# A change to a kernel

A Trainium2 kernel in raw Bass. Each change is traced through the code before it is run; then its result is given, and at the end why.

## The inputs

From the reference program:

~~~python
D_MODEL = 1024
BATCH = 1
SEQ = 256
DEPTH = 2
GRID_W = 64
CTX_LEN = 256
N_MIXERS = 4
N_MOD = 9
BLOCK_Q = 128
ROPE_BASE = 10000.0
EPS = 1e-6
NEG_INF = -1e30
D_FF = 2816
GQA_HEADS = 16
GQA_KV_HEADS = 4
GQA_HEAD_DIM = 64
GQA_WINDOW = 128
DIFF_HEADS = 8
DIFF_HEAD_DIM = 64
HGRN_HEADS = 8
HGRN_KEY_DIM = 128
HGRN_VAL_DIM = D_MODEL // HGRN_HEADS
HGRN_CHUNK = 64
MLA_HEADS = 16
MLA_Q_LORA = 256
MLA_KV_LORA = 256
MLA_NOPE = 64
MLA_ROPE = 32
MLA_V_DIM = 64
RET_HEADS = 4
RET_DK = 128
RET_DV = 128
RET_CHUNK = 128
RET_THETA = 10000.0
DIL_HEADS = 8
DIL_DH = 64
DIL_PATTERNS = ((128, 1), (512, 4), (2048, 16))
DIL_BLOCK = 128
ROPE_THETA = 500000.0
ROT_DIM = DIL_DH // 4
GLA_HEADS = 4
GLA_DK = (D_MODEL // 2) // GLA_HEADS
GLA_DV = D_MODEL // GLA_HEADS
GLA_LOWRANK = 16
GLA_TAU = 16.0
GLA_CHUNK = 64
FFN_HIDDEN = 2816
EVEN_IN = sum(EVEN_SIZES)
EVEN_MIX = RET_HEADS * RET_DV + DIL_HEADS * DIL_DH
GLA_IN = sum(GLA_SIZES)
GLA_MIX = GLA_HEADS * GLA_DV
def setup_inputs(seed=0):
    out = dict(first_inputs(seed))
    for name, value in second_inputs(seed + 1).items():
        if name != "x":
            out[name + "_2"] = value
    return out
def setup_inputs(seed=0):
    import zlib
    import numpy as np
    out = dict(_drawn_inputs(seed))
    spreads = {}
    factors = {'gqa_sinks': 8.0, 'diff_subln_w': 2.794, 'gla_b_a_2': 2.782}
    for name, (base, spread) in spreads.items():
        noise = np.random.default_rng([zlib.crc32(name.encode()), seed]).standard_normal(out[name].shape)
        drawn = base * np.exp(spread * noise) if base else spread * noise
        out[name] = jnp.asarray(drawn.astype(out[name].dtype))
    for name, factor in factors.items():
        out[name] = (out[name] * factor).astype(out[name].dtype)
    return out
~~~

## The kernel

This version passes the check below. Parts that the changes do not touch are left out, as marked.

~~~python
import math
from contextlib import ExitStack
import numpy as np
import concourse.bass as bass
from concourse import mybir
F32 = mybir.dt.float32
F32R = mybir.dt.float32r
U32 = mybir.dt.uint32
ACTF = mybir.ActivationFunctionType
ALU = mybir.AluOpType
AX = mybir.AxisListType
P = 128
S = 256
D = 1024
DT = D // P
FF = 2816
FT = FF // P
# ... lines 18 to 22 left out
H_GQA, KV_GQA, HD = 16, 4, 64
# ... lines 24 to 26 left out
H_GLA, GLA_DV, GLA_C, GLA_R = 4, 256, 64, 16
ADA_FIRST = 20
# ... lines 29 to 56 left out
    for kind in ("axial", "ret", "dil"):
# ... lines 58 to 87 left out
COL_AT = dict(zip(COLS, np.cumsum([0] + list(COLS.values()))[:-1].tolist()))
N_COLS = sum(COLS.values())
class Gemm:
    def __init__(self, kind, iters, k, t, src, rhs=None, ready=None, dst=None, gate=None, hid0=0, i0=0, ada=None, scale=None):
        self.scale = scale
        self.side = {}
        self.tiles_at = None
        self.mix = None
        self.kind, self.iters, self.k, self.t, self.src, self.rhs, self.ready = kind, iters, k, t, src, rhs, ready
        self.dst, self.gate, self.hid0, self.i0 = dst, gate, hid0, i0
        self.ada = ada
        self.order = [("w", b) for b in range(4)]
        self.down = kind == "res" and k == FT
        if self.down:
            self.order = [("w", b) for b in range(12)]
        self.n = len(self.order)
# ... lines 104 to 109 stand in the diff
    ctx = ExitStack()
    with ctx:
        def sem(name):
            return ctx.enter_context(nc.semaphore(name))
# ... lines 114 to 121 stand in the diff
        mods = sb("mods", [P, 2 * ADA_TILES, 2])
        scaleA = sb("scaleA", [P, 2, 3, DT, 2])
        gates = sb("gates", [P, 2, 3, DT, 2])
        halves = sb("halves", [P, 2, DT])
        cols = sb("cols", [P, N_COLS])
        csil = sb("csil", [P, DT, 2])
        c_all = sb("c_all", [P, 2, D])
        a_rows = sb("a_rows", [P, 2, D])
        a_prod = sb("a_prod", [P, D], mybir.dt.bfloat16)
        a_acc = sb("a_acc", [P, 4, 2])
        f_acc = sb("f_acc", [P, 12, 2])
        ones_d = sb("ones_d", [P, P])
        ones_e = sb("ones_e", [P, P])
        ones_1 = sb("ones_1", [P, P])
        ident = sb("ident", [P, P])
        sq = sb("sq", [P, 2, 2 * S])
        rstd = sb("rstd", [P, 2 * S])
        tn = sb("tn", [P, 2, 2 * S])
        sg = sb("sg", [P, 2, 2 * S])
        hf = tn
        eps = sb("eps", [P, 1])
        token = sb("token", [P, 16])
        root_seed = sb("root_seed", [P, 1])
        def arena(*specs):
            stack = ExitStack()
            got = [sb(n, s, d, stack) for n, s, d in specs]
# ... lines 148 to 154 stand in the diff
            ("g_proj", [P, 12, 2 * S], F32), ("g_ks", [P, 2, 2 * S], F32), ("g_vn", [P, 4, KV_GQA, HD], F32),
            ("g_mask", [P, 2, P], F32), ("g_maskr", [P, 2, P], F32R), ("g_identr", [P, P], F32R),
            ("g_swap", [P, P], F32), ("g_rt", [P, 2, 2 * S], F32), ("g_rc", [P, 2, 2 * S], F32),
            ("g_nsink", [P, 16], F32), *rope_t("g"),
            ("g_p", [P, 2, 2, 512], F32), ("g_pt", [P, 2, 2, 512], F32), ("g_max", [P, 2, 4], F32),
            ("g_nm", [P, 2, 4], F32), ("g_es", [P, 24, 4], F32), ("g_sum", [P, 2, 4], F32), ("g_den", [P, 2, 4], F32))
        (d_q, d_kv, d_vn, d_o, d_ss, d_lam, d_lw, d_cos, d_sin, d_rot, d_p, d_pt, d_small) = arena(
            ("d_q", [P, 8, S], F32), ("d_kv", [P, 16, 2 * S], F32), ("d_vn", [P, 4, 1024], F32),
            ("d_o", [P, 2, 1024], F32), ("d_ss", [P, 16], F32), ("d_lam", [64, 4], F32), ("d_lw", [P, 16], F32),
            *rope_t("d"), ("d_p", [P, 2, 2, 512], F32), ("d_pt", [P, 2, 512], F32), ("d_small", [P, 16, 8], F32))
        (r_proj, r_vn, r_vm, r_o, l_o, r_mask, r_dmask, r_sm, r_cos, r_sin, r_rot, l_cos, l_sin, l_rot, l_s, l_pt, l_small) = arena(
# ... lines 166 to 169 left out
        (a_proj, a_vn, a_kn, a_o, a_la, a_zm, a_b, a_el, a_st, a_sm, a_sum, a_mask, a_low, a_w2, a_ba, a_vm,
         a_wr, a_wh, a_wl) = arena(
# ... lines 172 to 179 left out
        psum = ctx.enter_context(nc.psum_tensor("bank", [P, 8, 512], F32))
        bank = [psum[:, i, :] for i in range(8)]
# ... lines 182 to 197 left out
        piece_done = sem("piece_done")
        act_bank = sem("act_bank")
        dve_bank = sem("dve_bank")
        res_done = sem("res_done")
        hid_high = sem("hid_high")
        hid_low = sem("hid_low")
        sq_ready = sem("sq_ready")
        sq_sum = sem("sq_sum")
        n_root = sem("n_root")
        n_mul = sem("n_mul")
# ... lines 208 to 213 stand in the diff
        arena_free = sem("arena_free")
        out_done = sem("out_done")
# ... lines 216 to 227 stand in the diff
                state["r0"] += 4 * g.iters
            else:
                state["e0"] += g.iters
            if g.ada is not None:
                state["a0"] += g.iters
            gemms.append(g)
# ... lines 234 to 244 stand in the diff
            n["defer"] = mode == "split" and shift is None and n["last"] is not None
            n["mul0"] = state["mul"]
            state["norms"] += 1
            state["split"] += DT if mode == "split" else 0
            state["mul"] += 0 if n["defer"] else DT
            if n["last"]:
                n["last"].norm = n
            steps.append(("norm", n))
            return n
# ... lines 254 to 256 left out
        def plain_norm(name, l, mode="split"):
            at = COL_AT[name] + DT * l
            return norm(S, lambda k, half: cols[:, at + k:at + k + 1], None, mode)
        def at(name, d):
            return A[name][bass.ds(d, 1), :, :, :].rearrange("o p k n -> (o p) k n")
        def ffn(n, t, gate, wg, wu, wd, ada=((KH, None),)):
            ready, hid0, i0 = (lambda k: (n_low, n["h0"] + k + 1)), state["hid"], 0
            for iters, tile in ada:
                def src(i, kind, b, i0=i0):
                    return at((wg, wu)[b % 2], i * 2 + (2 * i0 + b // 2))
                add(Gemm("up", iters, DT, t, src, x_scaled if n["defer"] else x_in, ready, hid0=hid0, i0=i0, ada=tile,
                         scale=n if n["defer"] else None))
# ... lines 269 to 275 left out
        def proj(n, w, iters, t, dst, col0=0, groups=None, side=None):
            src = (lambda i, _, b: at(w, i * 4 + (col0 // P + b))) if groups is None else (
                lambda i, _, b: at(w, groups[i] * 4 + col0 // P + b))
            g = add(Gemm("proj", iters, DT, t, src,
                            x_scaled if n["defer"] else x_in, lambda k: (n_low, n["h0"] + k + 1), dst=dst,
                            scale=n if n["defer"] else None))
            g.tiles_at, g.side = groups, side or {}
            return g
        def tile_of(g, i, b):
            return g.tiles_at[i] * 4 + b if g.tiles_at else i * 4 + b
# ... lines 286 to 289 left out
        def out_proj(w, t, ready, gate):
            return add(Gemm("res", 2, DT, t, lambda i, _, b: at(w, i * 4 + b),
                            x_in, ready, gate=gate))
# ... lines 293 to 333 left out
        last = (2 * ADA_TILES - A2) // 4
# ... lines 335 to 366 left out
        def d_bank(g, b):
            return (b // 3 if g.down else b) % 2
# ... lines 369 to 371 left out
        G_JOBS = [(p, t) for p in range(H_GQA // 2) for t in range(3)]
# ... lines 373 to 440 left out
        rs = {n: sem("ret_" + n) for n in ("sq", "og", "var", "root", "on", "high", "silu", "vc")}
        lam_prod, lam_sum, lam_exp = sem("lam_prod"), sem("lam_sum"), sem("lam_exp")
        gs = {n: sem("gla_" + n) for n in ("wsplit", "low", "lowc", "z", "znabs", "ln", "la", "b", "bs", "eb", "qt", "kt", "bd", "el",
# ... lines 444 to 447 left out
        for kind, what in steps:
# ... lines 449 to 467 left out
        def _(sp):
            sp.dma_start(c_all[:, :, :], A["c_all"]).then_inc(call_loaded, 16)
            for c in range(8):
# ... lines 471 to 473 left out
                if c == 3:
                    for j in range(3):
                        sp.dma_start(raw[:, j, :, :], gemms[0].src(0, "w", j)).then_inc(raw_ready[j], 16)
            for g in gemms:
                def load(i):
                    for j, (kind, b) in enumerate(g.order):
                        if g is gemms[0] and isinstance(i, int) and i == 0 and j < 3:
                            continue
                        if g.p0 > 0 or not isinstance(i, int):
                            sp.wait_ge(split_done, i * g.n + (g.p0 + j - 3))
                        sp.dma_start(raw[:, j % 4, 0:g.depth(j), :], g.src(i, kind, b)).then_inc(raw_ready[j % 4], 16)
# ... lines 485 to 495 left out
        def _(pool):
# ... lines 497 to 500 left out
            def load_tables(m):
                pool.wait_ge(arena_free, turn_before_mix[m])
                for dst, name in consts[m]:
# ... lines 504 to 506 left out
                    else:
                        src = A[name]
                        d = dst[tuple([slice(None)] * len(dst.shape))]
                        pool.dma_start(d, src).then_inc(tables, 16)
            def cosines(m, n):
                src, tile, _, cos, _ = ropes[m][n]
# ... lines 513 to 517 left out
                nc.gpsimd.tensor_tensor(rope_cos[m][:, n % 2, :].rearrange("p (e n) -> p e n", e=2), src[:, tile:tile + 2, 0:S],
                                        cos[:, :].rearrange("p (o n) -> p o n", o=1).to_broadcast([P, 2, S]),
                                        ALU.mult).then_inc(cos_done[m], 1)
            def ada_load(g):
                if g is gemms[0]:
                    pool.wait_ge(f_rows, 2)
                for t in range(g.ada - ADA_FIRST, g.ada - ADA_FIRST + 4 * g.iters):
                    if t > 1:
                        pool.wait_ge(ada_sum, 2 * t)
                    pool.dma_start(a_rows[:, t % 2, :].rearrange("p (k n) -> p k n", k=DT), at("ada_t", t)).then_inc(ada_in[t % 2], 16)
            def gather_squares(n):
                t = n["t"]
                for k in range(1, DT - 1):
# ... lines 531 to 535 left out
                    nc.gpsimd.tensor_tensor(sq[:, 0, 0:t], sq[:, 0, 0:t], sq[:, 1, 0:t], ALU.add).then_inc(sq_sum, 2 if k == 1 else 1)
# ... lines 537 to 548 left out
        def _(pe):
            pe.wait_ge(setup_done, 1)
            pe.wait_ge(csil_ready, 1)
            def first_chunks(c0, c1):
                for c in range(c0, c1):
                    pe.wait_ge(f_in[F_IN[c][0]], F_IN[c][1])
                    for k in range(2 * (c % 4), 2 * (c % 4) + 2):
                        last = nc.tensor.matmul(bank[7 - 2 * (c // 4)][0:2, :], csil[:, k, :], f_nat[:, c // 4, k, :],
                                                start=k == 0, stop=k == DT - 1)
                    if c % 4 == 3:
                        last.then_inc(f_rows, 1)
            def first_turns():
                for h in range(2):
                    pe.wait_ge(f_copied, h + 1)
                    for c in range(4):
                        last = nc.tensor.matmul(bank[4][:, 8 * h + 2 * c:8 * h + 2 * c + 2], sg[0:2, h, c * P:(c + 1) * P], ident[0:2, 0:2],
# ... lines 565 to 575 stand in the diff
                d, part = (b // 3, b % 3) if g.down else (b, 0)
                final = part == 2 or not g.down
                if g.kind == "res":
                    if part == 0:
                        pe.wait_ge(res_done, 4 * i + (g.r0 + d + 1))
                else:
                    pe.wait_ge(dve_bank if a else act_bank, 2 * (g.e0 + i) + (1 + b // 2))
                for k in range(g.depth(j)):
                    if first and g.kind == "res" and d == 0:
                        pe.wait_ge(*g.ready(k + DT * part))
                    last = three(g, j, b, k, k == 0 and part == 0, k == g.depth(j) - 1 and final)
                last.then_inc(piece_done, 1)
            def fresh_pieces(g, group):
                for k in range(DT):
                    for n, (j, b) in enumerate(group):
                        if k == 0:
                            pe.wait_ge(split_done, g.p0 + j + 1)
                            pe.wait_ge(dve_bank if b % 2 else act_bank, 2 * g.e0 + (1 + b // 2))
# ... lines 594 to 596 left out
                        if k == DT - 1:
                            last.then_inc(piece_done, 1)
# ... lines 599 to 676 left out
            def rope_turn(m, n):
                src, tile, rot, _, _ = ropes[m][n]
# ... lines 679 to 698 left out
            def banks_free(g):
                pe.wait_ge(act_bank, 2 * (g.e0 + g.iters) + 2)
                pe.wait_ge(dve_bank, 2 * (g.e0 + g.iters) + 2)
                pe.wait_ge(res_done, g.r0 + 2)
# ... lines 703 to 710 left out
            def dil_step(n):
                if n < len(L_JOBS):
                    h, t = L_JOBS[n]
                    r0 = 64 * (h % 2)
# ... lines 715 to 748 left out
            def gqa_scores(s):
# ... lines 750 to 762 left out
                if t < 2:
                    for m in range(2):
                        c0 = P if t == 0 else 0
# ... lines 766 to 768 left out
            def gqa_turn(s):
                parts = 2 if G_JOBS[s][1] == 2 else 1
                pe.wait_ge(g_sem["scaled"], s + 1)
# ... lines 772 to 775 left out
                for m in range(2):
                    for c in range(4):
                        at = (c % 2) * 2 + c // 2 if parts == 2 else c
# ... lines 779 to 809 left out
            def diff_scores(s):
# ... lines 811 to 815 left out
                for m in range(2):
                    r0 = 64 * m
# ... lines 818 to 896 left out
            def gla_low():
# ... lines 898 to 902 left out
                last.then_inc(gs["low"], 1)
# ... lines 904 to 908 left out
            def gla_sums():
                pe.wait_ge(gs["la"], 1)
                for h in range(H_GLA):
                    for t in range(2):
                        c0 = (h % 2) * S + t * P
# ... lines 914 to 937 left out
            def gla_out(h):
# ... lines 939 to 944 left out
                for e in range(2):
# ... lines 946 to 949 left out
                    for n in range(1, 4):
                        c0 = e * 256 + n * 64
# ... lines 952 to 975 left out
            for kind, what in steps:
# ... lines 977 to 980 left out
                elif kind == "mix":
                    mixes[what]()
        @block.scalar
        def _(act):
            count = [0]
            def link(ins):
                count[0] += 1
                ins.then_inc(act_self, 1)
                act.wait_ge(act_self, count[0])
            act.wait_ge(in_loaded, 48)
            act.wait_ge(setup_done, 1)
            nc.scalar.activation(csil[:, :, :], csil[:, :, :], ACTF.Silu).then_inc(csil_ready, 1)
            act.wait_ge(call_loaded, 16)
            nc.scalar.activation(c_all[:, :, :], c_all[:, :, :], ACTF.Silu).then_inc(call_ready, 1)
            def high(g, i, j):
                q, b = i * g.n + (g.p0 + j), j % 4
                act.wait_ge(raw_ready[b], i * (4 * g.n) + (g.p0 // 4 + j // 4 + 1) * 16)
                if g.p0 + j > 3 or not isinstance(i, int) or i > 0:
                    act.wait_ge(piece_done, q - 3)
                nc.scalar.activation(WH[:, b, 0:g.depth(j), :], raw[:, b, 0:g.depth(j), :], ACTF.Copy).then_inc(h_done, 1)
            def body(g, i, after):
# ... lines 1002 to 1014 stand in the diff
                    if g.kind == "up" and b == 2:
                        hidden(g, i, 0)
                    done = g.norm and (b % 3 == 2 or not g.down)
                    if done and g.norm["defer"]:
                        scaled_high(g.norm, res_tile(g, i, b))
# ... lines 1020 to 1031 stand in the diff
                    act.wait_ge(v_turned[m], n + 1)
                    nc.scalar.activation(v_groups(m)[n][1], v_bank(m, n).rearrange("p (g n) -> p g n", g=4),
                                         ACTF.Copy).then_inc(v_stored[m], 1)
                elif what == "swap":
                    act.wait_ge(kswap, n + 1)
                    nc.scalar.activation(g_ks[:, n, :], bank[6 + n], ACTF.Copy).then_inc(kswap_stored, 1)
                elif what == "softplus":
                    act.wait_ge(gs["znabs"], 2)
                    link(nc.scalar.activation(a_la[:, :, :], a_la[:, :, :], ACTF.Exp))
                    nc.scalar.activation(a_la[:, :, :], a_la[:, :, :], ACTF.Ln, bias=ones_1[:, 0:1]).then_inc(gs["ln"], 1)
                elif what == "eb":
                    act.wait_ge(gs["bs"], 1)
                    nc.scalar.activation(a_eb[:, :, :], a_b[:, :, :], ACTF.Exp).then_inc(gs["eb"], 1)
                elif what == "en":
                    act.wait_ge(gs["bd"], 1)
                    nc.scalar.activation(a_el[:, :, :], a_el[:, :, :], ACTF.Exp).then_inc(gs["el"], 1)
                    nc.scalar.activation(a_en[:, :, :], a_b[:, :, :], ACTF.Exp, scale=-1.0).then_inc(gs["eb"], 1)
                elif what == "kturn":
                    for t in range(2):
                        act.wait_ge(gs["kturn"], t + 1)
                        nc.scalar.activation(a_kn[:, t, :], bank[4 + t][:, :], ACTF.Copy).then_inc(gs["kstore"], 1)
                elif what == "silu" and m == 3:
# ... lines 1054 to 1061 left out
            def gla_silu(h):
                gate = a_proj[:, 16 + 2 * h:18 + 2 * h, :]
                for e in range(2):
                    act.wait_ge(*evicted(last_proj[3], 16 + 2 * h + e))
                nc.scalar.activation(gate, gate, ACTF.Silu).then_inc(gs["silu"], 1)
            def scaled_high(n, k):
                act.wait_ge(res_done, x_ready(n, k))
                nc.scalar.activation(XH[:, k, S:2 * S], xT[:, k, 0:S], ACTF.Copy, scale=n["weight"](k, 0)).then_inc(n_high, 1)
# ... lines 1070 to 1074 left out
            def hidden(g, i, half):
                f = i * 2 + (2 * g.i0 + half)
                act.wait_ge(dve_bank, 2 * (g.e0 + i) + (3 + half))
                nc.scalar.activation(HH[:, bass.ds(f, 1), 0:g.t], hf[:, half:half + 1, 0:g.t], ACTF.Copy).then_inc(hid_high, 1)
# ... lines 1079 to 1096 left out
            def norm_act(n):
# ... lines 1098 to 1107 left out
                nc.scalar.activation(rstd[:, 0:t], bank[6][:, 0:t], ACTF.Sqrt, bias=eps[:, 0:1]).then_inc(n_root, 1)
                if n["mode"] != "split" or n["defer"]:
                    return
                if n["i"] == 0:
                    for b in range(3):
                        high(gemms[0], 0, b)
                    for h in range(2):
                        act.wait_ge(f_rows, h + 1)
                        nc.scalar.activation(sg[0:2, h, :], bank[7 - 2 * h][0:2, :], ACTF.Copy).then_inc(f_copied, 1)
# ... lines 1117 to 1127 left out
            def dil_step(n):
                if 1 <= n <= len(L_JOBS):
# ... lines 1130 to 1133 left out
                    nc.scalar.activation(l_pt[:, s % 2, :], bank[5][:, 0:S], ACTF.Copy).then_inc(l_sem["pt"], 1)
# ... lines 1135 to 1139 left out
                if o is not None:
                    act.wait_ge(l_sem["o_turned"], o + 1)
                    nc.scalar.activation(XH[:, 4 + o, 0:S], bank[7][:, 0:S], ACTF.Copy).then_inc(l_sem["o_high"], 1)
            def ret_silu(n):
                gate = r_proj[:, 12 + 2 * n:14 + 2 * n, :]
                for e in range(2):
                    act.wait_ge(*evicted(last_proj[2], 12 + 2 * n + e))
                nc.scalar.activation(gate, gate, ACTF.Silu).then_inc(rs["silu"], 1)
            def mix0():
                n = len(G_JOBS)
                for s in range(n + 4):
                    if s >= 6 and s % 3 == 0:
                        pair_high((s - 6) // 3)
                    if 2 <= s < n + 2:
# ... lines 1154 to 1156 left out
                        nc.scalar.activation(g_pt[:, s % 2, :, :], psum[:, 4:6, :], ACTF.Copy).then_inc(g_sem["pt"], 1)
                    if s < n:
                        logits, nm = gqa_logits(s), gqa_small(g_nm, s)
                        parts = 2 if G_JOBS[s][1] == 2 else 1
                        p = g_p[:, s % 2, :, :].rearrange("p m (t n) -> p m t n", t=parts)
                        act.wait_ge(g_sem["nm"], s + 1)
                        if s >= 2:
                            act.wait_ge(g_sem["turned"], s - 1)
                            act.wait_ge(g_sem["scaled"], s - 1)
                        for m in range(2):
                            for c in range(parts):
                                i = m * parts + c
                                last = nc.scalar.activation(p[:, m, c, :], logits[:, m, c, :], ACTF.Exp, bias=nm[:, i:i + 1],
                                                            scale=HD ** -0.5, accum_out=g_sum[:, s % 2, i:i + 1])
# ... lines 1171 to 1177 left out
            def mix1():
                n = len(D_JOBS)
                for s in range(n + 5):
# ... lines 1181 to 1185 left out
                    if s < n:
# ... lines 1187 to 1189 left out
                        for m in range(2):
                            last = nc.scalar.activation(d_p[:, s % 2, m, :], bank[2 * (s % 2) + m], ACTF.Exp, bias=d_small[:, s, m:m + 1],
                                                        scale=HD ** -0.5, accum_out=d_small[:, s, 2 + m:3 + m])
# ... lines 1193 to 1205 left out
                for i in range(4):
                    act.wait_ge(dif_turned, i + 1)
                    nc.scalar.activation(XH[:, 2 * i:2 * i + 2, 0:S], bank[i][:, :].rearrange("p (e n) -> p e n", e=2), ACTF.Copy,
                                         scale=d_lw[:, 0:1]).then_inc(dif_high, 1)
            def mix2():
# ... lines 1211 to 1213 left out
                for s in range(1, H_RET + 3):
# ... lines 1215 to 1222 left out
                    if 2 <= s <= H_RET + 1:
# ... lines 1224 to 1227 left out
                        nc.scalar.activation(tn[:, h % 2, 0:S], bank[6 + h % 2][:, 0:S], ACTF.Sqrt, bias=eps[:, 0:1]).then_inc(rs["root"], 1)
                    if s >= 3:
                        h = s - 3
                        act.wait_ge(rs["on"], h + 1)
                        nc.scalar.activation(XH[:, h, 0:S], r_o[:, h, :], ACTF.Copy).then_inc(rs["high"], 1)
            def mix3():
                gla_silu(3)
                nc.scalar.activation(root_seed[:, :], eps[:, :], ACTF.Sqrt)
                for s in range(1, H_GLA + 3):
# ... lines 1237 to 1242 left out
                    if 2 <= s <= H_GLA + 1:
# ... lines 1244 to 1247 left out
                        nc.scalar.activation(tn[:, h % 2, 0:S], bank[6 + h % 2][:, 0:S], ACTF.Sqrt, bias=eps[:, 0:1]).then_inc(gs["root"], 1)
                    if s >= 3:
                        h = s - 3
                        act.wait_ge(gs["on"], h + 1)
                        nc.scalar.activation(XH[:, 2 * h:2 * h + 2, 0:S], a_o[:, 2 * h:2 * h + 2, :], ACTF.Copy).then_inc(gs["high"], 1)
# ... lines 1253 to 1264 left out
            act.wait_ge(n_mul, state["mul"])
# ... lines 1266 to 1268 left out
        def _(dve):
            count = [0]
            def link(ins):
                count[0] += 1
                ins.then_inc(dve_self, 1)
                dve.wait_ge(dve_self, count[0])
            turns = [0]
            def release():
                turns[0] += 1
                nc.vector.memset(token[:, turns[0]:turns[0] + 1], 0.0).then_inc(arena_free, 1)
            nc.vector.memset(ones_d[:, :], 1.0 / D)
            nc.vector.memset(ones_1[:, :], 1.0)
            nc.vector.memset(eps[:, :], EPS).then_inc(hid_low, 2)
            nc.vector.memset(ones_e[:, :], 1.0 / P).then_inc(setup_done, 1)
            nc.vector.memset(halves[:, 0, :], 0.5).then_inc(dve_bank, 2)
            nc.vector.memset(halves[:, 1, :], 1.0).then_inc(res_done, 2)
            nc.vector.memset(token[:, 0:1], 0.0).then_inc(act_bank, 2)
            nc.vector.memset(a_acc[:, :, :], 0.0).then_inc(ada_sum, 2)
            def low(g, i, j):
                b = j % 4
                dve.wait_ge(h_done, i * g.n + (g.p0 + j + 1))
# ... lines 1290 to 1293 left out
            def first_dot(c):
# ... lines 1295 to 1298 left out
                for half in range(2):
                    if c or half:
                        dve.wait_ge(f_dot, 2 * c + half)
                    nc.vector.tensor_tensor_reduce(out=a_prod[:, :], in0=f_t[:, c, :], in1=c_all[:, half, :], scale=1.0, scalar=0.0,
                                                   op0=ALU.mult, op1=ALU.add, accum_out=f_acc[:, c, half:half + 1]).then_inc(f_dot, 1)
            def first_keep(c0, n):
                dve.wait_ge(f_dot, 2 * (c0 + n))
                bias = cols[:, ab + 8 + c0:ab + 8 + c0 + n].rearrange("p (n o) -> p n o", o=1).to_broadcast([P, n, 2])
                nc.vector.tensor_tensor(mods[:, 8 + c0:8 + c0 + n, :], f_acc[:, c0:c0 + n, :], bias, ALU.add).then_inc(ada_out, n // 4)
            def first():
# ... lines 1309 to 1327 left out
                nc.vector.memset(token[:, 15:16], 0.0).then_inc(ada_out, 2)
# ... lines 1329 to 1332 left out
            def ada_dot(g, i, b):
                dve.wait_ge(ada_in[b % 2], i * 32 + ((g.ada - ADA_FIRST) // 2 + b // 2 + 1) * 16)
                if b == 0:
                    dve.wait_ge(ada_out, i + g.a0)
                for half in range(2):
                    dve.wait_ge(ada_sum, i * 8 + (2 * (g.ada - ADA_FIRST + b) + half + 2))
                    nc.vector.tensor_tensor_reduce(out=a_prod[:, :], in0=a_rows[:, b % 2, :], in1=c_all[:, half, :], scale=1.0,
                                                          scalar=0.0, op0=ALU.mult, op1=ALU.add, accum_out=a_acc[:, b, half:half + 1]).then_inc(ada_sum, 1)
            def ada_keep(g, i):
                tile = i * 4 + g.ada
                dve.wait_ge(ada_sum, i * 8 + (2 * (g.ada - ADA_FIRST) + 10))
                bias = cols[:, bass.ds(tile + ab, 4)].rearrange("p (n o) -> p n o", o=1).to_broadcast([P, 4, 2])
                nc.vector.tensor_tensor(mods[:, bass.ds(tile, 4), :], a_acc[:, :, :], bias, ALU.add).then_inc(ada_out, 1)
            def derive(t0, t1):
                dve.wait_ge(ada_out, t1 // 4)
                for l in range(2):
                    for n in range(3):
                        m0 = l * ADA_TILES + 3 * n * DT
                        if t0 < m0 + 2 * DT <= t1:
                            w0 = COL_AT["norm_w"] + (3 * l + n) * DT
                            w = cols[:, w0:w0 + DT].rearrange("p (n o) -> p n o", o=1).to_broadcast([P, DT, 2])
                            link(nc.vector.scalar_tensor_tensor(out=scaleA[:, l, n], in0=mods[:, m0 + DT:m0 + 2 * DT, :], scalar=1.0,
                                                                in1=w, op0=ALU.add, op1=ALU.mult))
                        if t0 < m0 + 3 * DT <= t1:
                            link(nc.vector.tensor_scalar(gates[:, l, n], mods[:, m0 + 2 * DT:m0 + 3 * DT, :],
# ... lines 1358 to 1383 stand in the diff
                                              bank[b][:, 0:t].rearrange("p (o n) -> p o n", o=1)).then_inc(dve_bank, 1)
                    if g.kind == "res" and (b % 3 == 2 or not g.down):
# ... lines 1386 to 1392 stand in the diff
                            cs = slice(half * S, half * S + S)
                            x = xT[:, bass.ds(d, 1), cs]
                            last = nc.vector.scalar_tensor_tensor(
                                out=x, in0=src[:, cs].rearrange("p (o n) -> p o n", o=1), scalar=g.gate(d, half), in1=x,
                                op0=ALU.mult, op1=ALU.add)
                        last.then_inc(res_done, 1)
                        if g.norm and g.norm["defer"]:
                            scaled_low(g.norm, res_tile(g, i, b))
                    if g.kind == "up" and b == 2:
                        hidden_low(g, i, 0)
                    if four_on(g, i, j, after):
                        low(*four_on(g, i, j, after))
                    if g.kind == "up" and g.ada is not None:
                        ada_dot(g, i, b)
                    if g.kind == "up" and b == 3:
                        hidden_low(g, i, 1)
                    for what, n in g.side.get((i, j), []) if g.side else []:
                        if what == "rope":
                            rope(g.mix, n)
                        elif what == "dil":
# ... lines 1413 to 1423 left out
            def scaled_low(n, k):
                dve.wait_ge(n_high, n["h0"] + k + 1)
                nc.vector.scalar_tensor_tensor(out=XL[:, k, S:2 * S], in0=xT[:, k, 0:S], scalar=n["weight"](k, 0),
                                               in1=XH[:, k, S:2 * S].bitcast(F32), op0=ALU.mult, op1=ALU.subtract).then_inc(n_low, 1)
            def hidden_low(g, i, half):
                f = i * 2 + (2 * g.i0 + half)
                dve.wait_ge(hid_high, g.hid0 + f + 1)
                nc.vector.tensor_tensor(HL[:, bass.ds(f, 1), 0:g.t], hf[:, half:half + 1, 0:g.t],
                                        HH[:, bass.ds(f, 1), 0:g.t].bitcast(F32), ALU.subtract).then_inc(hid_low, 1)
# ... lines 1433 to 1446 left out
            def norm_dve(n):
                t, i0 = n["t"], DT * n["i"]
# ... lines 1449 to 1455 left out
                def scaled(k):
                    if n["mode"] == "split" and k >= 2:
                        dve.wait_ge(n_low, n["h0"] + k - 1)
                    for half in range(t // S):
                        cs = slice(half * S, half * S + S)
                        dst = tn[:, k % 2, cs] if n["mode"] == "split" else xT[:, k, cs]
# ... lines 1462 to 1486 left out
            def dil_step(n):
                if n < len(L_JOBS):
# ... lines 1489 to 1494 left out
                    nc.vector.tensor_scalar(sm[:, 0:1], sm[:, 6:7], -HD ** -0.5, None, ALU.mult).then_inc(l_sem["nm"], 1)
# ... lines 1496 to 1499 left out
                if 2 <= n < len(L_JOBS) + 2:
# ... lines 1501 to 1504 left out
                    nc.vector.tensor_scalar(l_o[:, t, h * 64:h * 64 + 64], bank[6][:, 0:64], l_small[:, s, 6:7], None,
                                            ALU.mult).then_inc(l_sem["o_read"], 1)
# ... lines 1507 to 1519 left out
            def rope(m, n):
                src, tile, _, _, sin = ropes[m][n]
# ... lines 1522 to 1526 left out
                nc.vector.tensor_tensor(rt, rope_bank(m, n).rearrange("p (e n) -> p e n", e=2),
                                        sin[:, :].rearrange("p (o n) -> p o n", o=1).to_broadcast([P, 2, S]),
                                        ALU.mult).then_inc(rot_read[m], 1)
# ... lines 1530 to 1549 left out
            def gqa_scale(s):
# ... lines 1551 to 1556 left out
                parts = n // 2
# ... lines 1558 to 1562 left out
                last.then_inc(g_sem["scaled"], 1)
# ... lines 1564 to 1707 left out
            def mix3():
                for s in range(H_GLA + 3):
                    if s < H_GLA:
# ... lines 1711 to 1716 left out
                        for n in range(3):
                            if n == 0:
                                nc.vector.tensor_copy(a_st[:, h % 2, 0, :], gla_kv(h, n)).then_inc(gs["st"], 1)
                            else:
                                dve.wait_ge(gs["st"], 3 * h + n)
                                c0 = n * GLA_C + GLA_C - 1
# ... lines 1723 to 1765 left out
def kernel(**inputs):
# ... lines 1767 to 1774 left out
    for m in ("gate", "up", "down"):
        parts = [(f"ffn_w_{m}{s}", inputs[f"ffn_w_{m}"][s // 2, s % 2]) for s in range(4)]
# ... lines 1777 to 1787 left out
    both = np.stack([np.asarray(inputs["c"]).reshape(-1), np.asarray(inputs["c_ctx"]).reshape(-1)])
# ... lines 1789 to 1801 left out
    A = {n: nc.dram_tensor(f"in_{n}", a.shape, mybir.dt.from_np(a.dtype), kind="ExternalInput").ap() for n, a in arrays.items()}
    A["out"] = nc.dram_tensor("out_T", (D, S), F32, kind="ExternalOutput").ap()
# ... lines 1804 to 1806 left out
~~~

## The check

Each version is built for the chip and then run in the instruction-level simulator with its race detector on. The run must end, and the outputs must be finite and agree with the reference within bounds. A version can fail by a data race, a semaphore race, a deadlock, NaN or inf, wrong values, a read of memory that it has not written, or a refusal by the build. The simulator fills memory that was never written with NaN and refuses most reads of bytes that still belong to an earlier tile.

## Change 1, to the kernel above

~~~diff
--- before.py
+++ after.py
@@ -104,6 +104,10 @@
         self.p0 = self.e0 = self.r0 = self.a0 = 0
         self.norm = None
         self.tiles = 4
+    def parted(self, b):
+        return self.t == S and (self.kind != "res" or (b // 3 if self.down else b) < 3)
+    def parts(self):
+        return 3 if self.kind == "res" else 4
     def depth(self, j):
         return DOWN_K[self.order[j][1] % 3] if self.down else DT
 def build(nc, A):
@@ -114,8 +118,8 @@
         def sb(name, shape, dt=F32, stack=ctx):
             return stack.enter_context(nc.sbuf_tensor(name, shape, dt))
         xT = sb("xT", [P, DT, 2 * S])
-        XH = sb("XH", [P, DT, 2 * S], F32R)
-        XL = sb("XL", [P, DT, 2 * S], F32R)
+        XX = sb("XX", [P, DT, 2, 2 * S], F32R)
+        XH, XL = XX[:, :, 0, :], XX[:, :, 1, :]
         raw = sb("raw", [P, 4, DT, P])
         WH = sb("WH", [P, 4, DT, P], F32R)
         WL = sb("WL", [P, 4, DT, P], F32R)
@@ -148,7 +152,8 @@
             stack.close()
             return got
         f_nat, f_t = arena(("f_nat", [P, 2, DT, 512], F32), ("f_t", [P, 12, D], F32))
-        HH, HL = arena(("HH", [P, FT, 2 * S], F32R), ("HL", [P, FT, 2 * S], F32R))
+        (HX,) = arena(("HX", [P, FT, 2, 2 * S], F32R))
+        HH, HL = HX[:, :, 0, :], HX[:, :, 1, :]
         rope_t = lambda n: [(f"{n}_cos", [P, S], F32), (f"{n}_sin", [P, S], F32), (f"{n}_rot", [P, P], F32)]
         (g_proj, g_ks, g_vn, g_mask, g_maskr, g_identr, g_swap, g_rt, g_rc, g_nsink, g_cos, g_sin, g_rot, g_p, g_pt,
          g_max, g_nm, g_es, g_sum, g_den) = arena(
@@ -208,6 +213,8 @@
         n_high = sem("n_high")
         n_low = sem("n_low")
         sg_ready = sem("sg_ready")
+        part_ready = sem("part_ready")
+        part_added = sem("part_added")
         dve_self = sem("dve_self")
         act_self = sem("act_self")
         tables = sem("tables")
@@ -216,12 +223,15 @@
         def rows(w):
             return w.rearrange("(k p) n -> p k n", p=P)
         gemms = []
-        state = {"p0": 0, "e0": 0, "r0": 0, "norms": 0, "hid": 0, "split": 0, "mul": 0, "scaled": 0, "a0": ADA_FIRST // 4}
+        state = {"p0": 0, "e0": 0, "r0": 0, "norms": 0, "hid": 0, "split": 0, "mul": 0, "parts": 0, "scaled": 0, "a0": ADA_FIRST // 4}
         steps = []
         def add(g):
             g.s0 = state["scaled"]
-            if g.kind == "up" and g.scale:
+            if g.kind == "up" and g.t == S:
                 state["scaled"] += g.iters
+            g.c0 = state["parts"]
+            if g.t == S:
+                state["parts"] += g.iters * g.parts()
             g.p0, g.e0, g.r0, g.a0 = state["p0"], state["e0"], state["r0"], state["a0"]
             state["p0"] += g.n * g.iters
             if g.kind == "res":
@@ -234,11 +244,11 @@
             steps.append(("gemm", g))
             return g
         def x_in(k, t):
-            return XH[:, k, 0:t], XL[:, k, 0:t]
+            return XX[:, k, :, 0:t]
         def x_scaled(k, t):
-            return XH[:, k, S:S + t], XL[:, k, S:S + t]
+            return XX[:, k, :, S:S + t]
         def hid_in(k, t):
-            return HH[:, k, 0:t], HL[:, k, 0:t]
+            return HX[:, k, :, 0:t]
         def norm(t, weight, shift=None, mode="split"):
             n = dict(i=state["norms"], t=t, weight=weight, shift=shift, mode=mode, h0=state["split"],
                      last=gemms[-1] if gemms and gemms[-1].kind == "res" and steps[-1][0] != "norm" else None)
@@ -565,11 +575,16 @@
                                                 start=h == 0 and c == 0, stop=h == 1 and c == 3)
                     last.then_inc(f_rows, 1)
             def three(g, j, b, k, start, stop):
-                high, low = g.rhs(k + (DT * (b % 3) if g.down else 0), g.t)
-                o = (bank[4 + (b // 3 if g.down else b) % 2] if g.kind == "res" else bank[b])[:, 0:g.t]
-                nc.tensor.matmul(o, WH[:, j % 4, k, :], high, start=start, stop=False)
-                nc.tensor.matmul(o, WH[:, j % 4, k, :], low, start=False, stop=False)
-                return nc.tensor.matmul(o, WL[:, j % 4, k, :], high, start=False, stop=stop)
+                both = g.rhs(k + (DT * (b % 3) if g.down else 0), g.t)
+                o = bank[4 + (b // 3 if g.down else b) % 2] if g.kind == "res" else bank[b]
+                wh, wl = WH[:, j % 4, k, :], WL[:, j % 4, k, :]
+                if g.parted(b):
+                    nc.tensor.matmul(o, wh, both, start=start, stop=False)
+                    return nc.tensor.matmul(o[:, 0:S], wl, both[:, 0, :], start=False, stop=stop)
+                o = o[:, 0:g.t]
+                nc.tensor.matmul(o, wh, both[:, 0, :], start=start, stop=False)
+                nc.tensor.matmul(o, wh, both[:, 1, :], start=False, stop=False)
+                return nc.tensor.matmul(o, wl, both[:, 0, :], start=False, stop=stop)
             def piece(g, i, j, b, first):
                 a = b % 2
                 pe.wait_ge(split_done, i * g.n + (g.p0 + j + 1))
@@ -1002,13 +1017,13 @@
                 q = i * g.n + g.p0
                 t = g.t
                 for j, (kind, b) in enumerate(g.order):
-                    if g.kind == "up" and b % 2 == 0 and g.scale:
-                        act.wait_ge(act_bank, 2 * (g.e0 + i) + (3 + b // 2))
-                        nc.scalar.activation(sg[:, b // 2, 0:t], sg[:, b // 2, S:S + t], ACTF.Silu).then_inc(sg_ready, 1)
+                    if g.parted(b) and (not g.down or b % 3 == 2):
+                        act.wait_ge(piece_done, q + (j + 1))
+                        low_part(g, i, b)
                     elif g.kind == "up" and b % 2 == 0:
                         act.wait_ge(piece_done, q + (j + 1))
                         nc.scalar.activation(sg[:, b // 2, 0:t], bank[b][:, 0:t], ACTF.Silu).then_inc(act_bank, 1)
-                    if g.kind == "proj" and b % 2 == 0 and not g.scale:
+                    elif g.kind == "proj" and b % 2 == 0:
                         act.wait_ge(piece_done, q + (j + 1))
                         nc.scalar.activation(g.dst[:, bass.ds(tile_of(g, i, b), 1), 0:t], bank[b][:, 0:t].rearrange("p (o n) -> p o n", o=1),
                                              ACTF.Copy).then_inc(act_bank, 1)
@@ -1020,12 +1035,23 @@
                         square(g.norm, res_tile(g, i, b))
                     if four_on(g, i, j, after):
                         high(*four_on(g, i, j, after))
+                    if g.kind == "up" and b % 2 == 0 and t == S:
+                        act.wait_ge(act_bank, 2 * (g.e0 + i) + (3 + b // 2))
+                        nc.scalar.activation(sg[:, b // 2, 0:S], sg[:, b // 2, S:2 * S], ACTF.Silu).then_inc(sg_ready, 1)
                     if done and not g.norm["defer"]:
                         square(g.norm, res_tile(g, i, b))
                     if g.kind == "up" and b == 3:
                         hidden(g, i, 1)
                     for item in g.side.get((i, j), []) if g.side else []:
                         side(g, *item)
+            def low_part(g, i, b):
+                if g.kind == "up":
+                    out = (tn if b % 2 else sg)[:, b // 2, S:2 * S]
+                elif g.kind == "proj":
+                    out = g.dst[:, bass.ds(tile_of(g, i, b), 1), 0:S].rearrange("p o n -> p (o n)")
+                else:
+                    out = tn[:, d_bank(g, b), S:2 * S]
+                nc.scalar.activation(out, bank[4 + d_bank(g, b) if g.kind == "res" else b][:, S:2 * S], ACTF.Copy).then_inc(part_ready, 1)
             def side(g, what, n):
                 m = g.mix
                 if what == "v":
@@ -1358,26 +1384,44 @@
                                                          1.0 if n == 1 else 0.5, None, ALU.mult))
             dve.wait_ge(in_loaded, 48)
             release()
+            def add_part(g, i, b, part):
+                n = i * g.parts() + (g.c0 + (b // 3 if g.down else b) + 1)
+                dve.wait_ge(part_ready, n)
+                nc.vector.tensor_tensor(part, bank[4 + d_bank(g, b) if g.kind == "res" else b][:, 0:S], part, ALU.add).then_inc(part_added, 1)
+                dve.wait_ge(part_added, n)
             def body(g, i, after):
                 q, t = i * g.n + g.p0, g.t
                 for j, (kind, b) in enumerate(g.order):
                     if g.kind == "up":
                         half = b // 2
-                        if b % 2 == 0 and g.scale:
+                        if b % 2 == 0 and t == S:
                             dve.wait_ge(piece_done, q + (j + 1))
-                            nc.vector.tensor_tensor(sg[:, half, S:S + t], bank[b][:, 0:t], rstd[:, 0:t], ALU.mult).then_inc(act_bank, 1)
+                            gate = sg[:, half, S:2 * S]
+                            add_part(g, i, b, gate)
+                            if g.scale:
+                                nc.vector.tensor_tensor(gate, gate, rstd[:, 0:S], ALU.mult).then_inc(act_bank, 1)
+                            else:
+                                nc.vector.memset(token[:, 14:15], 0.0).then_inc(act_bank, 1)
                         if b % 2:
                             dve.wait_ge(piece_done, q + (j + 1))
-                            if g.scale:
+                            dve.wait_ge(hid_low, i * 2 + (g.hid0 + 2 * g.i0 + half + 1))
+                            up = bank[b][:, 0:t]
+                            if t == S:
+                                up = tn[:, half, S:2 * S]
+                                add_part(g, i, b, up)
                                 dve.wait_ge(sg_ready, i * 2 + (2 * g.s0 + 1 + half))
                             else:
                                 dve.wait_ge(act_bank, 2 * (g.e0 + i) + (3 + half))
-                            dve.wait_ge(hid_low, i * 2 + (g.hid0 + 2 * g.i0 + half + 1))
-                            nc.vector.tensor_tensor(hf[:, half, 0:t], sg[:, half, 0:t], bank[b][:, 0:t], ALU.mult).then_inc(dve_bank, 1)
-                    if g.kind == "proj" and g.scale:
+                            nc.vector.tensor_tensor(hf[:, half, 0:t], sg[:, half, 0:t], up, ALU.mult).then_inc(dve_bank, 1)
+                    if g.kind == "proj" and t == S:
                         dve.wait_ge(piece_done, q + (j + 1))
-                        nc.vector.tensor_tensor(g.dst[:, bass.ds(tile_of(g, i, b), 1), 0:t].rearrange("p o n -> p (o n)"), bank[b][:, 0:t],
-                                                rstd[:, 0:t], ALU.mult).then_inc(dve_bank if b % 2 else act_bank, 1)
+                        dst = g.dst[:, bass.ds(tile_of(g, i, b), 1), 0:S].rearrange("p o n -> p (o n)")
+                        add_part(g, i, b, dst)
+                        freed = dve_bank if b % 2 else act_bank
+                        if g.scale:
+                            nc.vector.tensor_tensor(dst, dst, rstd[:, 0:S], ALU.mult).then_inc(freed, 1)
+                        else:
+                            nc.vector.memset(token[:, 14:15], 0.0).then_inc(freed, 1)
                     elif g.kind == "proj" and b % 2:
                         dve.wait_ge(piece_done, q + (j + 1))
                         nc.vector.tensor_copy(g.dst[:, bass.ds(tile_of(g, i, b), 1), 0:t],
@@ -1386,7 +1430,12 @@
                         dve.wait_ge(piece_done, q + (j + 1))
                         d = res_tile(g, i, b)
                         src = bank[4 + d_bank(g, b)]
-                        if g.scale:
+                        if g.parted(b):
+                            src = tn[:, d_bank(g, b), S:2 * S]
+                            add_part(g, i, b, src)
+                            if g.scale:
+                                link(nc.vector.tensor_tensor(src, src, rstd[:, 0:S], ALU.mult))
+                        elif g.scale:
                             src = tn[:, d_bank(g, b), S:2 * S]
                             link(nc.vector.tensor_tensor(src, bank[4 + d_bank(g, b)][:, 0:t], rstd[:, 0:t], ALU.mult))
                         for half in range(t // S):
~~~

### Trace

1. The hunks in order.
 - Gemm gains `parted(b)` (t == 256; for "res" only output tiles 0 to 2) and `parts()` (3 or 4).
 - XH/XL become views of `XX [P,8,2,512]`; HH/HL become views of `HX [P,22,2,512]`.
 - New semaphores are `part_ready` and `part_added`; `state["parts"]` gives `g.c0`, and `g.s0` now counts every "up" with t == S.
 - rhs functions return one [P,2,t] view.
 - `three` issues a 512-column WH matmul and a 256-column WL matmul on parted tiles.
 - ACT copies bank columns 256:512 into sg, tn or dst (`low_part`); the Silu moves after `high`.
 - DVE adds bank columns 0:256 in place (`add_part`), then multiplies by rstd or increments through a token memset.

2. Space. XX holds 8*2*512*4 = 32768 bytes, the same as XH plus XL. HX holds 22*2*512*4 = 90112 bytes, the same as HH plus HL. No growth. HH is now an AP sliced again with `bass.ds(f, 1)`; `at` does the same to the APs in A. This closes.

3. Arithmetic and bits. For k=0, `matmul(o, wh, both, start=start)` writes 512 fp32 columns, exactly one 2 KiB bank. Columns 0:256 hold WH*high and 256:512 hold WH*low. The WL matmul adds to columns 0:256, whose bits the first matmul set. At k=1 both halves accumulate. The sum of the halves is the old three-product sum. The Trainium skill, page on PSUM, says start clears bits over the whole bank; each group owns its bank, so nothing is lost. Could the missing stop on columns 256:512 matter? That page measures stop as having no effect, and `first_turns` in the passing code sets stop only on its last small column slice.

4. Operand legality. Moving operand: F32R, partition dim first, then steps 512 and 1, 512 elements in all; the limit is 128x512. The output is 2-D and the moving view 3-D with equal counts. Whether the builder compares ranks is not printed; the skill does not say. The ACT copy reads PSUM and writes SBUF; each `add_part` has one PSUM input. Both are legal.

5. Counts. ACT increments `part_ready` once per parted tile: up and proj 4 per trip, res 3. Down does so at b = 2, 5, 8, not at b = 11, since 11//3 = 3. DVE waits for n = i*parts + c0 + d + 1: for a res at c0=0, trip 0 gives 1,2,3 and trip 1 gives 4,5,6. Both increments match. `sg_ready`: ACT adds 2 per trip for t == S, and DVE waits i*2 + 2*s0 + 1 + half; s0 uses the same condition. Only ACT increments `part_ready` and only DVE increments `part_added`, so no wait is met by a foreign increment.

6. Can ACT and DVE meet in one bank? ACT reads after `piece_done`; DVE reads only after `part_ready` n. PE rewrites an odd bank at trip 1, b=1 after dve_bank 2*e0+3, which DVE signals after its add; even banks use act_bank the same way. For res, tile d=2 waits res_done r0+3, meaning tile 0 was consumed. All three engines are chained.

7. The sg buffer in up. Trip i, b=0: ACT copies to sg[:,0,256:512], DVE adds, waits on `part_added`, scales or memsets with act_bank to 2(e0+i)+3; ACT then applies Silu and raises `sg_ready`. Does the next trip's ACT copy overwrite sg while its own Silu still reads? DVE at b=1 waits on `sg_ready` before raising dve_bank, and ACT's `hidden(g, i, 0)` waits for that dve_bank value. Half 1 closes through `hidden(g, i, 1)`. DVE's read of sg[:,0,0:256] precedes its next act_bank increment, so the next Silu write is ordered.

8. The tn buffer. Up uses tn[:,half,256:512] beside hf in 0:256, so they are disjoint. At trip 1, `piece_done` for b=1 follows dve_bank of trip 0, so the old part is read. Down tile 0 uses tn[:,0,256:512]; its `piece_done` follows the hidden data being ready, behind the last up multiply on DVE. Res tiles 0,1,2 use slots 0,1,0: tile 2 needs res_done r0+3, and trip 1 tile 1 needs r0+6, which is tile 3 of trip 0, the unparted one that may use slot 1 from DVE. `norm_dve` may write tn 256:512, but each up or proj Gemm that reads x waits on `n_low` for all k, and `out_proj` comes after its projection on PE.

9. Same-engine DVE reads after writes. The skill's VectorE page warns that the drain does not protect them. `add_part` ends with `dve.wait_ge(part_added, n)` before the multiply; res with scale uses `link` before the residual add. In the scaled up and proj paths the multiply itself carries the increment that readers wait for. Repeated memsets of token column 14 are separated by a later `add_part` wait, since a signal from the later add covers the earlier memset on this FIFO engine.

10. Deadlock. ACT now waits for `piece_done` j+1 before each `low_part`, ahead of `high` of piece j+4, but that `high` already waits for the same value. Trip 0 of up: PE 0; ACT copy 0; DVE add 0, act_bank; ACT high 4, Silu; DVE low 4; ACT copy 1; DVE add 1 with `sg_ready`; ACT copy 2, then `hidden` on dve_bank, already coming. No cycle. For res, `scaled_high` waits on res_done after its own copy was issued. At the last piece the same order holds.

11. Side items in proj. Odd tiles and scaled tiles now need ACT before eviction. Could an ACT side item, such as `gla_silu`, wait on a tile that ACT copies later in its own stream? The copy of tile (i,j) precedes the items at (i,j); an item tied to that or an earlier tile is safe. The side placement lines are left out, so an item placed ahead of its tile cannot be excluded. The printed final `gla_silu(3)` comes after the proj.

12. Destinations. `evicted` readers wait on act_bank or dve_bank, now raised after the add or the scale, so no half-finished tile is visible. ACT writing an arena tile follows `piece_done`, which puts it behind PE's use of HX. First reads of both halves of XX still stand behind the `n_low` wait, or in `out_proj` behind the mixer's ready wait, `high` and `low` both written.

13. Weighing. No fault follows from the printed lines. The riskiest new access is the in-place `add_part` on memory ACT wrote, beside ACT's read of the same bank; `dve.wait_ge(part_ready, n)` closes it, and `part_added` closes what follows. Residual doubt lies in the unseen side schedule and the 3-D moving operand. The forecast is a pass.

Verdict before the run: it passes the check (chance of passing: 82 in 100).

### Result

The version passed the check. It also gave the right result on a Trainium2 chip.

## Why change 1 passed

A near version failed with a data race:

~~~text
RaceCondition: Single-core race (core 0)
READ(tn) without proper synchronization with prior op WRITE(tn) which is DVE instruction #1624, but this READ is only synchronized with DVE instructions through #1622.
Prior Instruction I-17876 : DVE TensorTensor wait:S[part_ready]>=R[DVE_tmp_17873] out=[dt.float32@tn_set+256:[[1024, 128], [1, 256]]] in=[dt.float32@bank_set+512:[[4096, 128], [1, 256]], dt.float32@tn_set+256:[[1024, 128], [1, 256]]] op=AluOpType.add  update:S[dve_self]++1
[cut]
~~~

From that version to this one (the hunks that bear on the fault; 5 others are left out):

~~~diff
--- before.py
+++ after.py
@@ -1407,5 +1409,5 @@
                             if t == S:
                                 up = tn[:, half, S:2 * S]
-                                link(add_part(g, i, b, up))
+                                add_part(g, i, b, up)
                                 dve.wait_ge(sg_ready, i * 2 + (2 * g.s0 + 1 + half))
                             else:
~~~

The riskiest place is the in-place add on DVE, because the next DVE instruction reads what it wrote. The Trainium skill's VectorE page says the drain does not make such a read safe without a semaphore.

In this version `add_part` increments `part_added` and then runs `dve.wait_ge(part_added, n)`. Here `n` is `i * g.parts() + (g.c0 + ... + 1)`, so the target grows with the trip.

The near version used `link(add_part(g, i, b, up))`. `link` waits for `count[0]`, a Python number raised once per traced call. The message shows the add waiting on `S[part_ready]>=R[DVE_tmp_17873]`, a register value, so this body is emitted for a runtime `i`. In later trips `dve_self` has already reached the fixed target, and the wait passes before the new add completes. That fits "only synchronized with DVE instructions through #1622", while the add is #1624.

The add writes `tn_set+256` from `bank_set+512`, which is bank 1, so it is the up tile b = 1. The unnamed read is likely the `hf` multiply by `up`. The wait rule comes from the message and the skill page; the fixed count comes from the code.

One `link` remains in the parted residual branch under `g.scale`. `out_proj` passes no scale; the down Gemm's construction is left out.

The trace in hindsight. The forecast was right. Step 9 decided it: it names the DVE read after write and closes it with `dve.wait_ge(part_added, n)`. Step 5's count supports it, since the target is 1, 2, 3 on trip 0 and 4, 5, 6 on trip 1 for a res at c0 = 0. 

Step 9 also accepted `link` in the scaled residual branch without testing its fixed count against a runtime trip. Whether that branch is ever emitted rests on left-out lines. Step 11 rested on the left-out side schedule, and step 4 on an unprinted builder rule about operand ranks. The pass settles both for this kernel, and the chip's right result supports the 3-D moving operand there.

To carry over. When a change adds a same-engine read after write inside a body traced once for a runtime loop, check that the wait's target includes the trip index, and not only a counter kept in Python while building.
